# A change to a kernel

A Trainium2 kernel in Tile for eight cores. Each change is traced through the code before it is run; then its result is given, and at the end why.

## The inputs

From the reference program:

~~~python
D_MODEL = 1024
BATCH = 1
SEQ = 1024
DEPTH = 1
GRID_W = 64
CTX_LEN = 256
A_HEADS = 4
A_DK = 128
A_DV = 128
A_KW = A_HEADS * A_DK
A_VW = A_HEADS * A_DV
A_CHUNK = 16
B_WIDTH = 1024
B_HEADDIM = 64
B_HEADS = B_WIDTH // B_HEADDIM
B_GROUPS = 4
B_HPG = B_HEADS // B_GROUPS
B_STATE = 128
B_CONV = 5
B_CONV_CH = B_WIDTH + 2 * B_GROUPS * B_STATE
B_CHUNK = 128
IN_SIZES = (A_KW, A_KW, A_KW, A_VW, A_VW, B_WIDTH, B_CONV_CH, B_HEADS, B_HEADS, D_MODEL, D_MODEL)
IN_COLS = sum(IN_SIZES)
IN_SPLITS = tuple(int(s) for s in np.cumsum(IN_SIZES)[:-1])
DN_ALPHA = (2 * DEPTH) ** 0.25
DN_BETA = (8 * DEPTH) ** -0.25
LN_EPS = 1e-5
RMS_EPS = 1e-6
F_FLOOR = 1e-30
kernel_name = "hybrid_hgrn2_ssd_prefix_dit"
_first_inputs = setup_float32
_narrow_inputs = setup_float32
~~~

The reference program's inputs, by name, type and shape, before any split over the cores:

~~~text
x: bfloat16 [1, 1024, 1024]
c: bfloat16 [1, 1024]
ctx: bfloat16 [1, 256, 1024]
c_ctx: bfloat16 [1024]
w_mod: bfloat16 [1, 1024, 3072]
b_mod: bfloat16 [1, 3072]
w_in: bfloat16 [1, 1024, 7712]
a_lb_logits: bfloat16 [2, 1, 512]
a_norm_w: bfloat16 [1, 128]
b_conv_w: bfloat16 [1, 5, 2048]
b_conv_b: bfloat16 [1, 2048]
b_dt_bias: bfloat16 [1, 2, 16]
b_a_log: bfloat16 [1, 2, 16]
b_d: bfloat16 [1, 16]
b_norm_w: bfloat16 [1, 1024]
w_proj_a: bfloat16 [1, 512, 1024]
w_proj_b: bfloat16 [1, 1024, 1024]
w_out: bfloat16 [1, 1024, 1024]
ln_g: bfloat16 [1, 1024]
ln_b: bfloat16 [1, 1024]
~~~

## The kernel

This version passes the check below. Lines that stand in the diff are not repeated here, as marked.

~~~python
import math
import ml_dtypes
import numpy as np
import concourse.bass as bass
import concourse.tile as tile
from concourse import mybir
BF = mybir.dt.bfloat16
F32 = mybir.dt.float32
ACT = mybir.ActivationFunctionType
ALU = mybir.AluOpType
GROUPS = [list(range(8))]
D = 1024
ALPHA = 2.0 ** 0.25
LN_EPS = 1e-5
RMS_EPS = 1e-6
NFLOOR = -math.log(1e-30)
HS = (64, 32, 16, 8, 4, 2, 1)
C_QF, C_F, C_I, C_G, C_Z, C_X, C_B, C_C, C_DT, C_GA, C_GB = (
    0, 512, 1536, 2048, 2560, 3584, 4608, 5120, 5632, 5664, 6688)
def _tables():
    u = np.arange(128)[:, None]
    t = np.arange(128)[None, :]
    mp, ms, lm = [], [], []
    for h in HS:
        blk_t, sec_t = t // (2 * h), (t // h) % 2
        mid = blk_t * 2 * h + h
        p = np.where(sec_t == 1, (u >= mid) & (u <= t), (u > t) & (u < mid))
        s = np.where(sec_t == 0, (u >= t) & (u < mid), (u >= mid) & (u < t))
        mp.append(-1.0 * p)
        ms.append(-1.0 * s)
        lm.append(1.0 * ((u // (2 * h) == blk_t) & ((u // h) % 2 != sec_t)))
    mp.append(-1.0 * (u <= t))
    ms.append(-1.0 * (u >= t))
    lm.append(1.0 * (u == t))
    one = np.ones((128, 128))
# ... lines 36 to 42 stand in the diff
    return f(first), f(small), f(big), f(lmm)
def input_shard_spec():
    m = ("core_a", "core_b", "hbm")
    return {"w_mod": (None, None, m), "b_mod": (None, m)}
def kernel(tc, ins, outs):
    nc = tc.nc
    V, S, G, T, Y = nc.vector, nc.scalar, nc.gpsimd, nc.tensor, nc.sync
    out = outs[0]
    t_first, t_small, t_big, t_lm = (nc.inline_tensor(a, name=n) for a, n in zip(
        _tables(), ("tbl_first", "tbl_small", "tbl_big", "tbl_lm")))
    pid = nc.partition_id()
    half = pid % 2
    g = pid // 2
    x, ctx = ins["x"], ins["ctx"]
    w_in = ins["w_in"]
    def rev(ap2, n):
        dims = [list(d) for d in ap2.ap]
        st, cnt = dims[-1]
        assert cnt == n
        dims[-1] = [-st, cnt]
        return bass.AP(tensor=ap2.tensor, offset=ap2.offset + st * (n - 1), ap=dims)
    with (
        tc.sbuf_pool(name="const", bufs=1) as cp,
        tc.sbuf_pool(name="work", bufs=2) as wp,
        tc.sbuf_pool(name="over", bufs=1) as op,
        tc.psum_pool(name="ps", bufs=8) as pp,
    ):
        def X(shape, dt, name, off):
            return op.tile(shape, dt, name=name, offset=off)
        def P(shape, dt=F32):
            return pp.tile(shape, dt, tag="ps", name="ps")
        def C(shape, dt, name):
            return cp.tile(shape, dt, name=name)
        def wcols(dst, off, n, eng=Y):
            eng.dma_start(out=dst, in_=w_in[0, :, bass.ds(off, n)].rearrange("(k p) c -> p k c", p=128))
# ... lines 78 to 126 stand in the diff
        lm = C([128, 1024], BF, "lm")
        Y.dma_start(out=lm[:], in_=t_lm[:])
        Y.dma_start(out=raw[:, 64:80], in_=ins["b_d"][0:1, :].partition_broadcast(128))
        nw = C([128, 3], BF, "nw")
        Y.dma_start(out=nw[:, 0:1], in_=ins["a_norm_w"][0].unsqueeze(1))
        for j in range(2):
            Y.dma_start(out=nw[:, 1 + j:2 + j], in_=ins["b_norm_w"][0, bass.ds(256 * g + 128 * j, 128)].unsqueeze(1))
        eye = tf[:, 0:128]
        flip = C([128, 128], BF, "flip")
        V.tensor_copy(flip[:], tf[:, bass.ds(half * 128, 128)])
        ones = C([1, 512], BF, "ones")
        V.memset(ones[:], 1.0)
        sg = C([128, 16], F32, "sg")
        ccf = cc[:].rearrange("p v k -> p (v k)")
        S.activation(out=sg[:], in_=ccf, func=ACT.Exp, scale=-1.0)
        ca = C([128, 2, 8], BF, "ca")
        V.tensor_scalar(sg[:], sg[:], 1.0, None, ALU.add)
        V.reciprocal(sg[:], sg[:])
        V.tensor_mul(ca[:].rearrange("p v k -> p (v k)"), sg[:], ccf)
        pm = P([128, 6])
        for j in range(3):
            o = pm[:, 2 * j:2 * j + 2]
            for k in range(8):
                T.matmul(o, lhsT=wm[:, k, 128 * j:128 * j + 128], rhs=ca[:, :, k], start=(k == 0), stop=False)
            T.matmul(o, lhsT=bm[:, 128 * j:128 * j + 128], rhs=ones[:, 0:2], start=False, stop=True)
        mine = C([128, 6], F32, "mine")
        V.tensor_copy(mine[:], pm[:])
        mod = C([128, 8, 6], F32, "mod")
        with tc.collective(replica_groups=GROUPS, shared_outs=[mod[:]], sems=1) as cl:
            r = cl.sems[0]
            n = cl.remote_dma_broadcast_einops(mod[:], mine[:], remote_sem=r, repeat="R p f -> S p R f")
            cl.wait_inc(r, n, acquire=[mod[:]])
# ... lines 159 to 176 stand in the diff
            V.tensor_scalar(hl[:, k, :], hl[:, k, :], sc1[:, k, 0:1], modv[:, k, 0:1], ALU.mult, ALU.add)
        prow = C([128, 20], BF, "prow")
        for i, o in enumerate((16 * half, 16 - 16 * half)):
            V.tensor_copy(prow[:, 4 * i:4 * i + 4], raw[:, bass.ds(o + 4 * g, 4)])
# ... lines 181 to 213 stand in the diff
        cw2 = C([128, 2, 4, 5], F32, "cw2")
        V.tensor_copy(cw2[:, 0], pcw[:, :, 0:5])
        for j in range(5):
            V.tensor_copy(cw2[:, 1, :, j], pcw[:, :, 4 - j])
        cws = C([128, 20], F32, "cws")
        V.tensor_scalar(cws[:], cw2[:, bass.ds(half, 1)].rearrange("p o a j -> p (o a j)"), 0.5, None, ALU.mult)
        dg = X([128, 4, 5, 128], BF, "dg", 61344)
        uc = X([128, 3, 260], BF, "uc", 55424)
        ul = X([128, 4, 8, 68], BF, "ul", 56992)
        V.memset(uc[:], 0.0)
        V.memset(ul[:], 0.0)
# ... lines 225 to 239 stand in the diff
            if i < 4:
# ... lines 241 to 252 stand in the diff
            T.matmul(p[:], lhsT=cbh[:, 128 * i:128 * i + 128], rhs=ones[:, 0:256], start=False, stop=True)
# ... lines 254 to 260 stand in the diff
                T.matmul(pv, lhsT=dg[:, i, j, :], rhs=ul[:, i, :, j:j + 64], start=(j == 0), stop=False)
            T.matmul(p[:], lhsT=cbh[:, 128 * i:128 * i + 128], rhs=ones[:], start=False, stop=True)
# ... lines 263 to 327 stand in the diff
        with tc.collective(replica_groups=GROUPS, shared_outs=[allst[:]], sems=1) as cl:
# ... lines 329 to 337 stand in the diff
            for k in range(8):
                T.matmul(p[:], lhsT=hT(2 + c, k), rhs=w2[:, k, :], start=(k == 0), stop=(k == 7))
# ... lines 340 to 345 stand in the diff
            for k in range(8):
                T.matmul(p[:], lhsT=wg[:, k, 128 * i:128 * i + 128], rhs=hl[:, k, :], start=(k == 0), stop=(k == 7))
            S.activation(out=gs[:, :, i, :], in_=p[:].rearrange("p (r t) -> p r t", t=64), func=ACT.Tanh, scale=0.5)
        rg = C([128, 8, 4, 64], BF, "rg")
        with tc.collective(replica_groups=GROUPS, shared_outs=[rg[:]], sems=1) as cl:
            r = cl.sems[0]
            n = cl.remote_dma_broadcast_einops(
# ... lines 353 to 398 stand in the diff
        V.tensor_copy(dcol[64:128, :], prow[64:128, 17:20:2])
# ... lines 400 to 408 stand in the diff
                    o = p[:, l - 4 * hh, :]
                    if l == 7:
                        T.matmul(o, lhsT=kd[:, 128 * c:128 * c + 128], rhs=qT[:, 128 * c:128 * c + 128], start=True, stop=True)
                        continue
                    h = HS[l]
                    ov = o.rearrange("p (b s h) -> p b s h", s=2, h=h)
                    for d in range(2):
                        xx = E[d][:, c, l, :]
# ... lines 417 to 427 stand in the diff
            V.tensor_tensor(cb[:], p[:, 0:1, :].to_broadcast([128, 2, 128]), inc.rearrange("p (d t) -> p d t", d=2), ALU.mult)
            pl = P([128, 512])
            for d in range(2):
                rh = wp.tile([128, 4, 128], BF, name="rh")
                for h in range(4):
                    V.tensor_scalar(rh[:, h, :], inc[:, 128 * d:128 * d + 128], ma[:, 2 + c, 4 * d + h:4 * d + h + 1], None, ALU.mult)
# ... lines 434 to 463 stand in the diff
            S.activation(out=jk[:], in_=yt[:], func=ACT.Square, accum_out=ms[:, 1:2])
# ... lines 465 to 472 stand in the diff
            pt = P([128, 3, 128], BF)
            for j in range(3):
# ... lines 475 to 480 stand in the diff
            n = cl.remote_dma_broadcast_einops(
# ... lines 482 to 487 stand in the diff
        for hh in range(2):
            p = P([128, 512])
            for k in range(4):
                dk = wp.tile([128, 128], F32, name="dk")
                V.tensor_scalar(dk[:], eye, modv[:, 16 + 4 * hh + k, 0:1], 0.5, ALU.mult, ALU.mult)
# ... lines 493 to 510 stand in the diff
            a4 = ta[:].rearrange("p (m s) t -> p m s t", s=2)
# ... lines 512 to 549 stand in the diff
~~~

## The check

Each version is built for the chip and then run in the instruction-level simulator with its race detector on. The run must end, and the outputs must be finite and agree with the reference within bounds. A version can fail by a data race, a semaphore race, a deadlock, NaN or inf, wrong values, a read of memory that it has not written, or a refusal by the build. The simulator fills memory that was never written with NaN and refuses most reads of bytes that still belong to an earlier tile. Tile gives a tile its slot at its first write; tiles of one tag take their slots in the order in which the code first writes them, while other ready work may be reordered; a deadlock over slots is found when the kernel is built. The race detector takes semaphore waits and drains, with what follows from them, as order. Queue order serves between TensorE's matmuls and transposes, except in the row-tile case below; on another engine it does not order a compute instruction's write after an earlier compute instruction's read, whatever the distance. It also counts as data races, when nothing orders them, two engines on one PSUM bank and 32-partition quadrant, reads included; two matmuls from different row tiles of one tiling mode into one bank and quadrant; and two Pool instructions in which different Q7 cores both read or both write the same 16 partitions, the cores being counted from each operand's start partition. A wait on an engine's compute instruction covers its earlier compute instructions. Most reads of SBUF or PSUM bytes last written under another tensor's name are refused, padding included.

## Change 1, to the kernel above

~~~diff
--- before.py
+++ after.py
@@ -36,7 +36,7 @@
     eye = np.eye(128)
     first = np.concatenate([eye, eye[:, ::-1]], 1)
     small = np.concatenate(
-        [-1.0 * (u > t), -1.0 * (u < t), 1.0 * (u <= t), 1.0 * (u >= t), -one], 1)
+        [-1.0 * (u > t), -1.0 * (u < t), 1.0 * (u <= t), 1.0 * (u >= t), -1.0 * (u <= t), -1.0 * (u >= t), -one], 1)
     big = np.concatenate(mp + ms, 1)
     lmm = np.concatenate(lm, 1)
     f = lambda a: np.ascontiguousarray(a.astype(ml_dtypes.bfloat16))
@@ -78,49 +78,44 @@
         S.preload_act_table_set("natural_log_exp_and_others")
         cc = C([128, 2, 8], BF, "cc")
         Y.dma_start(out=cc[:, 0, :], in_=ins["c"][0].rearrange("(p k) -> p k", k=8))
-        S.dma_start(out=cc[:, 1, :], in_=ins["c_ctx"][:].rearrange("(p k) -> p k", k=8))
+        Y.dma_start(out=cc[:, 1, :], in_=ins["c_ctx"][:].rearrange("(p k) -> p k", k=8))
+        tf = C([128, 256], BF, "tf")
+        S.dma_start(out=tf[:], in_=t_first[:])
+        bm = C([1, 384], BF, "bm")
+        S.dma_start(out=bm[:], in_=ins["b_mod"][:])
         wm = X([128, 8, 384], BF, "wm", 45184)
         Y.dma_start(out=wm[:], in_=ins["w_mod"][0].rearrange("(p k) c -> p k c", k=8))
-        bm = C([1, 384], BF, "bm")
-        S.dma_start(out=bm[:], in_=ins["b_mod"][:])
-        tf = C([128, 256], BF, "tf")
-        S.dma_start(out=tf[:], in_=t_first[:])
         xc = [X([128, D], BF, f"xc{i}", 41088 + 2048 * i) for i in range(2)]
         for i in range(2):
-            S.dma_start(out=xc[i][:], in_=ctx[0, bass.ds(128 * i + half * (128 - 256 * i), 128), :])
+            Y.dma_start(out=xc[i][:], in_=ctx[0, bass.ds(128 * i + half * (128 - 256 * i), 128), :])
         xl = [X([128, D], BF, f"xl{i}", 32896 + 2048 * i) for i in range(4)]
         for i in range(4):
-            (S if i % 2 else Y).dma_start(out=xl[i][:], in_=x[0, bass.ds(128 * i + half * (896 - 256 * i), 128), :])
+            Y.dma_start(out=xl[i][:], in_=x[0, bass.ds(128 * i + half * (896 - 256 * i), 128), :])
         w1 = X([128, 8, 392], BF, "w1", 16384)
         wcols(w1[:, :, 0:128], C_I + 128 * g, 128)
-        wcols(w1[:, :, 128:132], C_DT + 16 * half + 4 * g, 4, S)
-        wcols(w1[:, :, 132:136], C_DT + 16 - 16 * half + 4 * g, 4, S)
+        wcols(w1[:, :, 128:132], C_DT + 16 * half + 4 * g, 4)
+        wcols(w1[:, :, 132:136], C_DT + 16 - 16 * half + 4 * g, 4)
         wcols(w1[:, :, 136:264], C_F + 512 * half + 128 * g, 128)
         raw = C([128, 80], BF, "raw")
         Y.dma_start(out=raw[:, 0:32], in_=ins["b_dt_bias"][:].rearrange("o d h -> o (d h)").partition_broadcast(128))
-        S.dma_start(out=raw[:, 32:64], in_=ins["b_a_log"][:].rearrange("o d h -> o (d h)").partition_broadcast(128))
+        Y.dma_start(out=raw[:, 32:64], in_=ins["b_a_log"][:].rearrange("o d h -> o (d h)").partition_broadcast(128))
         wc = X([128, 8, 640], BF, "wc", 22656)
         wcols(wc[:, :, 0:256], C_X + 256 * g, 256)
         wcols(wc[:, :, 256:384], C_B + 128 * g, 128)
-        cwr = C([6, 512], BF, "cwr")
-        for o, src, n in ((0, 256 * g, 256), (256, 1024 + 128 * g, 128), (384, 1536 + 128 * g, 128)):
-            S.dma_start(out=cwr[0:5, o:o + n], in_=ins["b_conv_w"][0, :, bass.ds(src, n)])
-        cbr = C([1, 512], BF, "cbr")
-        for o, src, n in ((0, 256 * g, 256), (256, 1024 + 128 * g, 128), (384, 1536 + 128 * g, 128)):
-            S.dma_start(out=cbr[:, o:o + n], in_=ins["b_conv_b"][:, bass.ds(src, n)])
+        tsm = C([128, 896], BF, "tsm")
+        Y.dma_start(out=tsm[:], in_=t_small[:])
+        mus = [tsm[:, 0:128], tsm[:, 128:256]]
+        inc = tsm[:, 256:512]
+        ninc = [tsm[:, 512:640], tsm[:, 640:768]]
+        neg1 = tsm[:, 768:896]
         wcols(w1[:, :, 264:392], C_F + 512 - 512 * half + 128 * g, 128)
         wcols(wc[:, :, 384:512], C_C + 128 * g, 128)
         wcols(wc[:, :, 512:640], C_QF + 128 * g, 128)
-        tsm = C([128, 640], BF, "tsm")
-        Y.dma_start(out=tsm[:], in_=t_small[:])
-        mus = [tsm[:, 0:128], tsm[:, 128:256]]
-        inc = tsm[:, 256:512]
-        neg1 = tsm[:, 512:640]
-        tb = C([128, 2, 1024], BF, "tb")
-        Y.dma_start(out=tb[:], in_=t_big[:].rearrange("p (d m) -> p d m", d=2))
         w2 = X([128, 8, 384], BF, "w2", 66464)
         wcols(w2[:, :, 0:128], C_G + 128 * g, 128)
         wcols(w2[:, :, 128:384], C_Z + 256 * g, 256)
+        tb = C([128, 2, 1024], BF, "tb")
+        Y.dma_start(out=tb[:], in_=t_big[:].rearrange("p (d m) -> p d m", d=2))
         wg = X([128, 8, 512], BF, "wg", 72608)
         wcols(wg[:, :, 0:256], C_GA + 256 * g, 256)
         wcols(wg[:, :, 256:512], C_GB + 256 * g, 256)
@@ -159,18 +154,28 @@
         modv = mod[:].rearrange("p r (j v) -> p (r j) v", v=2)
         sc1 = C([128, 8, 2], F32, "sc1")
         V.tensor_scalar(sc1[:], modv[:, 8:16, :], 1.0, None, ALU.add)
+        cwr = C([6, 512], BF, "cwr")
+        cbr = C([1, 512], BF, "cbr")
+        for o, src, n in ((0, 256 * g, 256), (256, 1024 + 128 * g, 128), (384, 1536 + 128 * g, 128)):
+            G.dma_start(out=cwr[0:5, o:o + n], in_=ins["b_conv_w"][0, :, bass.ds(src, n)])
+        for o, src, n in ((0, 256 * g, 256), (256, 1024 + 128 * g, 128), (384, 1536 + 128 * g, 128)):
+            G.dma_start(out=cbr[:, o:o + n], in_=ins["b_conv_b"][:, bass.ds(src, n)])
         hc = X([128, 8, 256], BF, "hc", 51328)
         hl = C([128, 8, 512], BF, "hl")
-        for k in range(8):
-            p = P([128, 2, 128], BF)
-            for i in range(2):
-                T.transpose(p[:, i, :], xc[i][:, 128 * k:128 * k + 128], flip[:])
-            S.copy(hc[:, k, :], p[:].rearrange("p a b -> p (a b)"))
+        for k in range(0, 8, 2):
+            p = P([128, 2, 2, 128], BF)
+            for kk_ in range(2):
+                for i in range(2):
+                    T.transpose(p[:, kk_, i, :], xc[i][:, 128 * (k + kk_):128 * (k + kk_) + 128], flip[:])
+            S.copy(hc[:, k:k + 2, :], p[:].rearrange("p k a b -> p k (a b)"))
         for k in range(8):
             p = P([128, 4, 128], BF)
             for i in range(4):
                 T.transpose(p[:, i, :], xl[i][:, 128 * k:128 * k + 128], flip[:])
-            S.copy(hl[:, k, :], p[:].rearrange("p a b -> p (a b)"))
+            if k % 2:
+                S.copy(hl[:, k, :], p[:].rearrange("p a b -> p (a b)"))
+            else:
+                V.tensor_copy(hl[:, k, :], p[:].rearrange("p a b -> p (a b)"))
         for k in range(8):
             V.tensor_scalar(hc[:, k, :], hc[:, k, :], sc1[:, k, 1:2], modv[:, k, 1:2], ALU.mult, ALU.add)
         for k in range(8):
@@ -181,33 +186,36 @@
             V.tensor_copy(prow[:, 8 + 4 * i:12 + 4 * i], raw[:, bass.ds(32 + o + 4 * g, 4)])
         ea = C([128, 8], F32, "ea")
         S.activation(out=ea[:], in_=prow[:, 8:16], func=ACT.Exp)
-        nb = C([128, 6, 256], BF, "nb")
-        kk = C([128, 6, 256], BF, "kk")
+        nb = [C([128, 6, 128], BF, "nb_p"), C([128, 6, 128], BF, "nb_s")]
+        kk = [C([128, 6, 128], BF, "kk_p"), C([128, 6, 128], BF, "kk_s")]
         vv = C([128, 6, 128], BF, "vv")
         dt = C([128, 6, 8], F32, "dt")
         ma = C([128, 6, 8], BF, "ma")
         def hT(ch, k):
             return hc[:, k, 128 * ch:128 * ch + 128] if ch < 2 else hl[:, k, 128 * (ch - 2):128 * (ch - 2) + 128]
+        def forget(f, e, e2, n8, nbo, kko):
+            V.scalar_tensor_tensor(nbo, f, -1.0, e2, ALU.mult, ALU.max)
+            V.tensor_scalar(nbo, nbo, NFLOOR, None, ALU.min)
+            S.activation(out=e, in_=nbo, func=ACT.Exp, scale=-1.0)
+            V.tensor_scalar(kko, e, -1.0, 1.0, ALU.mult, ALU.add)
         def fstage(ch):
-            n = 256 if ch >= 2 else 128
-            p = P([128, 392])
+            p = P([128, 264])
             for k in range(8):
-                T.matmul(p[:, 0:136 + n], lhsT=hT(ch, k), rhs=w1[:, k, 0:136 + n], start=(k == 0), stop=(k == 7))
+                T.matmul(p[:], lhsT=hT(ch, k), rhs=w1[:, k, 0:264], start=(k == 0), stop=(k == 7))
             y = wp.tile([128, 8], F32, name="y")
-            e = wp.tile([128, 264], F32, name="e")
-            e2 = wp.tile([128, 264], F32, name="e2")
+            e = wp.tile([128, 136], F32, name="e")
+            e2 = wp.tile([128, 136], F32, name="e2")
             V.tensor_tensor(y[:], p[:, 128:136], prow[:, 0:8], ALU.add)
             V.tensor_scalar(e[:, 0:8], y[:], 40.0, None, ALU.min)
-            V.tensor_scalar(e[:, 8:8 + n], p[:, 136:136 + n], -1.0, 40.0, ALU.mult, ALU.min)
+            V.tensor_scalar(e[:, 8:136], p[:, 136:264], -1.0, 40.0, ALU.mult, ALU.min)
             S.copy(vv[:, ch, :], p[:, 0:128])
-            S.activation(out=e[:, 0:8 + n], in_=e[:, 0:8 + n], func=ACT.Exp)
-            S.activation(out=e2[:, 0:8 + n], in_=e[:, 0:8 + n], func=ACT.Ln, bias=1.0)
+            S.activation(out=e[:], in_=e[:], func=ACT.Exp)
+            S.activation(out=e2[:], in_=e[:], func=ACT.Ln, bias=1.0)
             V.tensor_tensor(dt[:, ch, :], y[:], e2[:, 0:8], ALU.max)
             V.tensor_mul(ma[:, ch, :], dt[:, ch, :], ea[:])
-            V.scalar_tensor_tensor(nb[:, ch, 0:n], p[:, 136:136 + n], -1.0, e2[:, 8:8 + n], ALU.mult, ALU.max)
-            V.tensor_scalar(nb[:, ch, 0:n], nb[:, ch, 0:n], NFLOOR, None, ALU.min)
-            S.activation(out=e[:, 0:n], in_=nb[:, ch, 0:n], func=ACT.Exp, scale=-1.0)
-            V.tensor_scalar(kk[:, ch, 0:n], e[:, 0:n], -1.0, 1.0, ALU.mult, ALU.add)
+            forget(p[:, 136:264], e[:, 8:136], e2[:, 8:136], 8, nb[0][:, ch, :], kk[0][:, ch, :])
+        for ch in range(6):
+            fstage(ch)
         pcw = P([128, 4, 6], BF)
         for i in range(4):
             T.transpose(pcw[:, i, 0:5], cwr[0:5, 128 * i:128 * i + 128], eye[0:5, 0:5])
@@ -225,15 +233,18 @@
         for i in range(4):
             for j in range(5):
                 V.tensor_scalar(dg[:, i, j, :], eye, cws[:, 5 * i + j:5 * i + j + 1], None, ALU.mult)
-        for ch in range(6):
-            fstage(ch)
-        for i in range(3):
+        cbh = C([1, 512], BF, "cbh")
+        V.tensor_scalar(cbh[:], cbr[:], 0.5, None, ALU.mult)
+        qT = C([128, 512], BF, "qT")
+        xs = C([128, 6, 384], BF, "xs")
+        xcm = C([128, 4, 512], BF, "xcm")
+        xcc = C([128, 3, 256], BF, "xcc")
+        def up_ctx(i):
             p = P([128, 256])
             for k in range(8):
                 T.matmul(p[:], lhsT=wc[:, k, 128 * i:128 * i + 128], rhs=hc[:, k, :], start=(k == 0), stop=(k == 7))
             S.copy(uc[:, i, 2:258], p[:])
-        qT = C([128, 512], BF, "qT")
-        for i in range(5):
+        def up_lat(i):
             p = P([128, 512])
             for k in range(8):
                 T.matmul(p[:], lhsT=wc[:, k, 128 * i:128 * i + 128], rhs=hl[:, k, :], start=(k == 0), stop=(k == 7))
@@ -241,12 +252,7 @@
                 S.copy(ul[:, i, :, 2:66], p[:].rearrange("p (a b) -> p a b", b=64))
             else:
                 S.copy(qT[:], p[:])
-        xs = C([128, 6, 384], BF, "xs")
-        xcm = C([128, 4, 512], BF, "xcm")
-        xcc = C([128, 3, 256], BF, "xcc")
-        cbh = C([1, 512], BF, "cbh")
-        V.tensor_scalar(cbh[:], cbr[:], 0.5, None, ALU.mult)
-        for i in range(3):
+        def conv_ctx(i):
             p = P([128, 256])
             for j in range(5):
                 T.matmul(p[:], lhsT=dg[:, i, j, :], rhs=uc[:, i, j:j + 256], start=(j == 0), stop=False)
@@ -254,7 +260,7 @@
             th = wp.tile([128, 512], BF, name="th")
             S.activation(out=th[:, 0:256], in_=p[:], func=ACT.Tanh)
             V.scalar_tensor_tensor(xcc[:, i, :], th[:, 0:256], 1.0, p[:], ALU.add, ALU.mult)
-        for i in range(4):
+        def conv_lat(i):
             p = P([128, 512])
             pv = p[:].rearrange("p (a b) -> p a b", b=64)
             for j in range(5):
@@ -263,65 +269,76 @@
             th = wp.tile([128, 512], BF, name="th")
             S.activation(out=th[:], in_=p[:], func=ACT.Tanh)
             V.scalar_tensor_tensor(xcm[:, i, :], th[:], 1.0, p[:], ALU.add, ALU.mult)
-        for ch in range(6):
+        def flipx(ch):
             p = P([128, 384], BF)
             for i in range(3):
                 src = xcc[:, i, 128 * ch:128 * ch + 128] if ch < 2 else xcm[:, i, 128 * (ch - 2):128 * (ch - 2) + 128]
                 T.transpose(p[:, 128 * i:128 * i + 128], src, eye)
-            S.copy(xs[:, ch, :], p[:])
-        bT, cT = xcm[:, 2, :], xcm[:, 3, :]
+            V.tensor_copy(xs[:, ch, :], p[:])
+        for i in range(3):
+            up_ctx(i)
+        for i in range(3):
+            up_lat(i)
+        decF = C([128, 152], F32, "decF")
+        ps = P([128, 150])
+        for d in range(2):
+            a = ma[:, :, 4 * d:4 * d + 4]
+            T.matmul(ps[:, 24 * d:24 * d + 24], lhsT=ninc[d], rhs=a, start=True, stop=True)
+            T.matmul(ps[:, 48 + 24 * d:72 + 24 * d], lhsT=mus[d], rhs=a, start=True, stop=True)
+        T.matmul(ps[:, 96:144], lhsT=neg1, rhs=ma[:].rearrange("p c a -> p (c a)"), start=True, stop=True)
+        for ch in range(6):
+            T.matmul(ps[:, 144 + ch:145 + ch], lhsT=nb[0][:, ch, :], rhs=neg1[:, 0:1], start=True, stop=True)
+        S.activation(out=decF[:, 0:150], in_=ps[:], func=ACT.Exp)
+        ecum = lambda d, ch: decF[:, 24 * d + 4 * ch:24 * d + 4 * ch + 4]
+        tot = lambda d, ch, h: decF[:, 96 + 8 * ch + 4 * d + h:97 + 8 * ch + 4 * d + h]
+        dsa = C([128, 2, 6, 4], F32, "dsa")
+        V.tensor_tensor(dsa[:], dt[:].rearrange("p c (d h) -> p d c h", d=2),
+                        decF[:, 48:96].rearrange("p (d c h) -> p d c h", d=2, c=6), ALU.mult)
+        kh = [C([128, 6, 128], BF, "kh_p"), C([128, 6, 128], BF, "kh_s")]
+        def khat(d, a, b):
+            p = P([128, 512])
+            n = 128 * (b - a)
+            T.matmul(p[:, 0:n], lhsT=mus[d], rhs=nb[d][:, a:b, :].rearrange("p c k -> p (c k)"), start=True, stop=True)
+            eu = wp.tile([128, 512], BF, name="eu")
+            S.activation(out=eu[:, 0:n], in_=p[:, 0:n], func=ACT.Exp)
+            V.tensor_mul(kh[d][:, a:b, :].rearrange("p c k -> p (c k)"), kk[d][:, a:b, :].rearrange("p c k -> p (c k)"), eu[:, 0:n])
+        xw = [C([128, 6, 4, 64], BF, "xw_p"), C([128, 6, 4, 64], BF, "xw_s")]
+        def scale_x(dst, a, b, f):
+            V.tensor_tensor(dst, xs[:, a:b, 0:256].rearrange("p c (h e) -> p c h e", h=4),
+                            f.unsqueeze(3).to_broadcast([128, b - a, 4, 64]), ALU.mult)
+        def update(ch, d):
+            pu = P([128, 384])
+            T.matmul(pu[:, 0:128], lhsT=kh[d][:, ch, :], rhs=vv[:, ch, :], start=True, stop=True)
+            T.matmul(pu[:, 128:384], lhsT=xs[:, ch, 256:384], rhs=xw[d][:, ch].rearrange("p h e -> p (h e)"), start=True, stop=True)
+            return pu
         ST = [C([128, 384], F32, "stp"), C([128, 384], F32, "sts")]
         stb = C([128, 2, 4, 384], BF, "stb")
-        dec = C([128, 6, 24], F32, "dec")
-        deca = C([128, 6, 2], F32, "deca")
-        uu = C([128, 6, 2, 384], BF, "uu")
-        xd = C([128, 4, 2, 256], BF, "xd")
-        def ustage(ch):
-            lat = ch >= 2
-            nd = 2 if lat else 1
-            ps = P([128, 26])
-            for d in range(2):
-                a = ma[:, ch, 4 * d:4 * d + 4]
-                T.matmul(ps[:, 4 * d:4 * d + 4], lhsT=tb[:, d, 896:1024], rhs=a, start=True, stop=True)
-                T.matmul(ps[:, 8 + 4 * d:12 + 4 * d], lhsT=mus[d], rhs=a, start=True, stop=True)
-            T.matmul(ps[:, 16:24], lhsT=neg1, rhs=ma[:, ch, :], start=True, stop=True)
-            for d in range(nd):
-                T.matmul(ps[:, 24 + d:25 + d], lhsT=nb[:, ch, 128 * d:128 * d + 128], rhs=neg1[:, 0:1], start=True, stop=True)
-            S.activation(out=dec[:, ch, :], in_=ps[:, 0:24], func=ACT.Exp)
-            S.activation(out=deca[:, ch, 0:nd], in_=ps[:, 24:24 + nd], func=ACT.Exp)
-            pe = P([128, 256])
-            for d in range(nd):
-                T.matmul(pe[:, 128 * d:128 * d + 128], lhsT=mus[d], rhs=nb[:, ch, 128 * d:128 * d + 128], start=True, stop=True)
-            eu = wp.tile([128, 256], BF, name="eu")
-            S.activation(out=eu[:, 0:128 * nd], in_=pe[:, 0:128 * nd], func=ACT.Exp)
-            kh = wp.tile([128, 256], BF, name="kh")
-            V.tensor_mul(kh[:, 0:128 * nd], kk[:, ch, 0:128 * nd], eu[:, 0:128 * nd])
-            ds_ = wp.tile([128, 8], F32, name="ds")
-            V.tensor_mul(ds_[:], dt[:, ch, :], dec[:, ch, 8:16])
-            for d in range(nd):
-                xw = wp.tile([128, 4, 64], BF, name="xw")
-                V.tensor_tensor(xw[:], xs[:, ch, 0:256].rearrange("p (h e) -> p h e", h=4),
-                                ds_[:, 4 * d:4 * d + 4].unsqueeze(2).to_broadcast([128, 4, 64]), ALU.mult)
-                if lat:
-                    V.tensor_tensor(xd[:, ch - 2, d, :].rearrange("p (h e) -> p h e", h=4),
-                                    xs[:, ch, 0:256].rearrange("p (h e) -> p h e", h=4),
-                                    dt[:, ch, 4 * d:4 * d + 4].unsqueeze(2).to_broadcast([128, 4, 64]), ALU.mult)
-                pu = P([128, 384])
-                T.matmul(pu[:, 0:128], lhsT=kh[:, 128 * d:128 * d + 128], rhs=vv[:, ch, :], start=True, stop=True)
-                T.matmul(pu[:, 128:384], lhsT=xs[:, ch, 256:384], rhs=xw[:].rearrange("p h e -> p (h e)"), start=True, stop=True)
-                S.copy(uu[:, ch, d, :], pu[:])
-        def advance(ch, d):
+        def advance(ch, d, u, da):
             s = ST[d]
             if ch >= 2:
-                V.tensor_copy(stb[:, d, ch - 2, :], s[:])
-            V.scalar_tensor_tensor(s[:, 0:128], s[:, 0:128], deca[:, ch, d:d + 1], uu[:, ch, d, 0:128], ALU.mult, ALU.add)
-            sb = s[:, 128:384].rearrange("p (h e) -> p h e", h=4)
-            V.tensor_tensor(sb, sb, dec[:, ch, 16 + 4 * d:20 + 4 * d].unsqueeze(2).to_broadcast([128, 4, 64]), ALU.mult)
-            V.tensor_tensor(s[:, 128:384], s[:, 128:384], uu[:, ch, d, 128:384], ALU.add)
+                S.copy(stb[:, d, ch - 2, :], s[:])
+            V.scalar_tensor_tensor(s[:, 0:128], s[:, 0:128], da, u[:, 0:128], ALU.mult, ALU.add)
+            for h in range(4):
+                sl = slice(128 + 64 * h, 192 + 64 * h)
+                V.scalar_tensor_tensor(s[:, sl], s[:, sl], tot(d, ch, h), u[:, sl], ALU.mult, ALU.add)
         V.memset(ST[0][:], 0.0)
-        for ch in range(6):
-            ustage(ch)
-            advance(ch, 0)
+        for i in range(3):
+            conv_ctx(i)
+        khat(0, 0, 2)
+        flipx(0)
+        flipx(1)
+        scale_x(xw[0][:, 0:2], 0, 2, dsa[:, 0, 0:2, :])
+        for i in range(3):
+            conv_lat(i)
+        khat(0, 2, 6)
+        for ch in range(2):
+            advance(ch, 0, update(ch, 0), decF[:, 144 + ch:145 + ch])
+        for a in (2, 4):
+            flipx(a)
+            flipx(a + 1)
+            scale_x(xw[0][:, a:a + 2], a, a + 2, dsa[:, 0, a:a + 2, :])
+            for ch in (a, a + 1):
+                advance(ch, 0, update(ch, 0), decF[:, 144 + ch:145 + ch])
         fin = C([128, 384], BF, "fin")
         V.tensor_copy(fin[:], ST[0][:])
         allst = C([128, 8, 384], BF, "allst")
@@ -329,9 +346,37 @@
             r = cl.sems[0]
             n = cl.remote_dma_broadcast_einops(allst[:], fin[:], remote_sem=r, repeat="R p f -> S p R f")
             cl.wait_inc(r, n, acquire=[allst[:]])
+        pf = P([128, 4, 128])
+        for c in range(4):
+            for k in range(8):
+                T.matmul(pf[:, c, :], lhsT=hT(2 + c, k), rhs=w1[:, k, 264:392], start=(k == 0), stop=(k == 7))
+        pff = pf[:].rearrange("p c k -> p (c k)")
+        fe = C([128, 512], F32, "fe")
+        fe2 = C([128, 512], F32, "fe2")
+        V.tensor_scalar(fe[:], pff, -1.0, 40.0, ALU.mult, ALU.min)
+        S.activation(out=fe[:], in_=fe[:], func=ACT.Exp)
+        S.activation(out=fe2[:], in_=fe[:], func=ACT.Ln, bias=1.0)
+        forget(pff, fe[:], fe2[:], 0, nb[1][:, 2:6, :].rearrange("p c k -> p (c k)"), kk[1][:, 2:6, :].rearrange("p c k -> p (c k)"))
+        up_lat(4)
+        up_lat(3)
+        khat(1, 2, 6)
+        scale_x(xw[1][:, 2:6], 2, 6, dsa[:, 1, 2:6, :])
+        ps2 = P([128, 4])
+        for c in range(4):
+            T.matmul(ps2[:, c:c + 1], lhsT=nb[1][:, 2 + c, :], rhs=neg1[:, 0:1], start=True, stop=True)
+        das = C([128, 4], F32, "das")
+        S.activation(out=das[:], in_=ps2[:], func=ACT.Exp)
+        us = C([128, 4, 384], F32, "us")
+        for c in range(4):
+            S.copy(us[:, c, :], update(2 + c, 1)[:])
+        conv_lat(3)
+        bT, cT = xcm[:, 2, :], xcm[:, 3, :]
+        xd = C([128, 2, 4, 256], BF, "xd")
+        for d in range(2):
+            scale_x(xd[:, d].rearrange("p c (h e) -> p c h e", h=4), 2, 6, dt[:, 2:6, 4 * d:4 * d + 4])
         V.tensor_copy(ST[1][:], allst[:, bass.ds(2 * g + 1 - half, 1), :].rearrange("p o f -> p (o f)"))
         for c in (3, 2, 1, 0):
-            advance(2 + c, 1)
+            advance(2 + c, 1, us[:, c, :], das[:, c:c + 1])
         sag = C([128, 4, 384], BF, "sag")
         for c in range(4):
             p = P([128, 384])
@@ -340,6 +385,34 @@
             th = wp.tile([128, 512], BF, name="th")
             S.activation(out=th[:, 0:384], in_=p[:], func=ACT.Tanh, scale=0.5)
             V.scalar_tensor_tensor(sag[:, c, :], th[:, 0:384], 1.0, p[:], ALU.add, ALU.mult)
+        nwf = C([128, 3], F32, "nwf")
+        V.tensor_scalar(nwf[:], nw[:], 0.5, None, ALU.mult)
+        E = [X([128, 4, 8, 128], BF, "e_p", 0), X([128, 4, 8, 128], BF, "e_s", 8192)]
+        kT = [C([128, 512], BF, "kt_p"), C([128, 512], BF, "kt_s")]
+        kd = C([128, 512], BF, "kd")
+        for d in range(2):
+            p = P([128, 4, 128], BF)
+            for c in range(4):
+                T.transpose(p[:, c, :], kk[d][:, 2 + c, :], eye)
+            S.copy(kT[d][:], p[:].rearrange("p a b -> p (a b)"))
+        V.tensor_add(kd[:], kT[0][:], kT[1][:])
+        for d in range(2):
+            for hh in range(2):
+                for c in range(4):
+                    p = P([128, 4, 128])
+                    T.matmul(p[:].rearrange("p a b -> p (a b)"), lhsT=nb[d][:, 2 + c, :],
+                             rhs=tb[:, d, 512 * hh:512 * hh + 512], start=True, stop=True)
+                    S.activation(out=E[d][:, c, 4 * hh:4 * hh + 4, :], in_=p[:], func=ACT.Exp)
+                for l in range(4 * hh, 4 * hh + 4):
+                    if l == 7:
+                        V.tensor_tensor(E[d][:, :, 7, :], E[d][:, :, 7, :], qT[:].rearrange("p (c t) -> p c t", c=4), ALU.mult)
+                        continue
+                    h = HS[l]
+                    ev = E[d][:, :, l, :].rearrange("p c (b s h) -> p c b s h", s=2, h=h)
+                    for sd in range(2):
+                        src = qT if (sd == 1) == (d == 0) else kT[d]
+                        sv = src[:].rearrange("p (c b s h) -> p c b s h", c=4, s=2, h=h)
+                        V.tensor_tensor(ev[:, :, :, sd, :], ev[:, :, :, sd, :], sv[:, :, :, sd, :], ALU.mult)
         gs = C([128, 8, 4, 64], BF, "gs")
         for i in range(4):
             p = P([128, 512])
@@ -353,46 +426,6 @@
                 rg[:].rearrange("p r i t -> p r (i t)"), gs[:].rearrange("p r i t -> p r (i t)"),
                 remote_sem=r, rearrange="R p S f -> S p R f")
             cl.wait_inc(r, n, acquire=[rg[:]])
-        wpa = X([128, 4, D], BF, "wpa", 51328)
-        wpb = X([128, 8, D], BF, "wpb", 16384)
-        wo = X([128, 8, D], BF, "wo", 32896)
-        Y.dma_start(out=wpa[:], in_=ins["w_proj_a"][0].rearrange("(k p) c -> p k c", p=128))
-        Y.dma_start(out=wpb[:], in_=ins["w_proj_b"][0].rearrange("(k p) c -> p k c", p=128))
-        Y.dma_start(out=wo[:], in_=ins["w_out"][0].rearrange("(k p) c -> p k c", p=128))
-        lng = X([128, D], BF, "lng", 59520)
-        lnb = X([128, D], BF, "lnb", 61568)
-        Y.dma_start(out=lng[:], in_=ins["ln_g"][0:1, :].partition_broadcast(128))
-        Y.dma_start(out=lnb[:], in_=ins["ln_b"][0:1, :].partition_broadcast(128))
-        xr = X([128, D], BF, "xr", 63616)
-        Y.dma_start(out=xr[0:64, :], in_=x[0, bass.ds(64 * pid, 64), :])
-        Y.dma_start(out=xr[64:128, :], in_=x[0, bass.ds(960 - 64 * pid, 64), :])
-        nwf = C([128, 3], F32, "nwf")
-        V.tensor_scalar(nwf[:], nw[:], 0.5, None, ALU.mult)
-        E = [X([128, 4, 8, 128], BF, "e_p", 0), X([128, 4, 8, 128], BF, "e_s", 8192)]
-        kT = [C([128, 512], BF, "kt_p"), C([128, 512], BF, "kt_s")]
-        kd = C([128, 512], BF, "kd")
-        for c in range(4):
-            for d in range(2):
-                for hh in range(2):
-                    p = P([128, 4, 128])
-                    T.matmul(p[:].rearrange("p a b -> p (a b)"), lhsT=nb[:, 2 + c, 128 * d:128 * d + 128],
-                             rhs=tb[:, d, 512 * hh:512 * hh + 512], start=True, stop=True)
-                    S.activation(out=E[d][:, c, 4 * hh:4 * hh + 4, :], in_=p[:], func=ACT.Exp)
-        for d in range(2):
-            p = P([128, 4, 128], BF)
-            for c in range(4):
-                T.transpose(p[:, c, :], kk[:, 2 + c, 128 * d:128 * d + 128], eye)
-            S.copy(kT[d][:], p[:].rearrange("p a b -> p (a b)"))
-        V.tensor_add(kd[:], kT[0][:], kT[1][:])
-        for d in range(2):
-            for l, h in enumerate(HS):
-                ev = E[d][:, :, l, :].rearrange("p c (b s h) -> p c b s h", s=2, h=h)
-                for sd in range(2):
-                    src = qT if (sd == 1) == (d == 0) else kT[d]
-                    sv = src[:].rearrange("p (c b s h) -> p c b s h", c=4, s=2, h=h)
-                    eng = V
-                    eng.tensor_tensor(ev[:, :, :, sd, :], ev[:, :, :, sd, :], sv[:, :, :, sd, :], ALU.mult)
-            V.tensor_tensor(E[d][:, :, 7, :], E[d][:, :, 7, :], qT[:].rearrange("p (c t) -> p c t", c=4), ALU.mult)
         V.tensor_copy(prow[:, 16:20], raw[:, bass.ds(64 + 4 * g, 4)])
         dcol = C([128, 2], F32, "dcol")
         V.tensor_copy(dcol[0:64, :], prow[0:64, 16:20:2])
@@ -400,9 +433,8 @@
         dgd = C([128, 2, 128], BF, "dgd")
         for j in range(2):
             V.tensor_scalar(dgd[:, j, :], eye, dcol[:, j:j + 1], None, ALU.mult)
-        ysend = C([128, 8, 3, 64], BF, "ysend")
-        for c in range(4):
-            sm = wp.tile([128, 8, 128], BF, name="sm")
+        def pre(c):
+            sm = wp.tile([128, 8, 128], BF, name="sm", bufs=4)
             for hh in range(2):
                 p = P([128, 4, 128])
                 for l in range(4 * hh, 4 * hh + 4):
@@ -417,11 +449,6 @@
                         T.matmul(ov[:, :, 1 - d, :], lhsT=xx, rhs=xx.rearrange("p (b s h) -> p b s h", s=2, h=h)[:, :, 1 - d, :],
                                  start=True, stop=True)
                 V.tensor_tensor(sm[:, 4 * hh:4 * hh + 4, :], p[:], lm[:, 512 * hh:512 * hh + 512].rearrange("p (a b) -> p a b", a=4), ALU.mult)
-            po = P([128, 128])
-            for l in range(8):
-                T.matmul(po[:], lhsT=sm[:, l, :], rhs=vv[:, 2 + c, :], start=(l == 0), stop=False)
-            for d in range(2):
-                T.matmul(po[:], lhsT=E[d][:, c, 7, :], rhs=stb[:, d, c, 0:128], start=False, stop=(d == 1))
             p = P([128, 2, 128])
             T.matmul(p[:, 0, :], lhsT=bT[:, 128 * c:128 * c + 128], rhs=cT[:, 128 * c:128 * c + 128], start=True, stop=True)
             cb = wp.tile([128, 2, 128], BF, name="cb")
@@ -434,30 +461,36 @@
                 T.matmul(pl[:], lhsT=mus[d], rhs=rh[:].rearrange("p h t -> p (h t)"), start=(d == 0), stop=(d == 1))
             L = wp.tile([128, 4, 128], BF, name="L")
             S.activation(out=L[:].rearrange("p h t -> p (h t)"), in_=pl[:], func=ACT.Exp)
-            W = wp.tile([128, 2, 4, 128], BF, name="W")
+            W = wp.tile([128, 2, 4, 128], BF, name="W", bufs=4)
             for d in range(2):
                 V.tensor_tensor(W[:, d], L[:], cb[:, d:d + 1, :].to_broadcast([128, 4, 128]), ALU.mult)
+            return sm, W
+        ysend = C([128, 8, 3, 64], BF, "ysend")
+        def post(c, sm, W):
+            po = P([128, 128])
+            for l in range(8):
+                T.matmul(po[:], lhsT=sm[:, l, :], rhs=vv[:, 2 + c, :], start=(l == 0), stop=False)
+            for d in range(2):
+                T.matmul(po[:], lhsT=E[d][:, c, 7, :], rhs=stb[:, d, c, 0:128], start=False, stop=(d == 1))
+            pi = P([128, 2, 256])
+            for d in range(2):
+                T.matmul(pi[:, d, :], lhsT=cT[:, 128 * c:128 * c + 128], rhs=stb[:, d, c, 128:384], start=True, stop=True)
+            yi = wp.tile([128, 2, 256], BF, name="yi")
+            for d in range(2):
+                V.tensor_tensor(yi[:, d].rearrange("p (h e) -> p h e", h=4), pi[:, d].rearrange("p (h e) -> p h e", h=4),
+                                ecum(d, 2 + c).unsqueeze(2).to_broadcast([128, 4, 64]), ALU.mult)
             py = P([128, 256])
             for j in range(2):
                 T.matmul(py[:, 128 * j:128 * j + 128], lhsT=xcm[:, j, 128 * c:128 * c + 128], rhs=dgd[:, j, :],
                          start=(j == 0), stop=False)
             for h in range(4):
                 for d in range(2):
-                    T.matmul(py[:, 64 * h:64 * h + 64], lhsT=W[:, d, h, :], rhs=xd[:, c, d, 64 * h:64 * h + 64],
-                             start=False, stop=(h == 3 and d == 1))
-            pi = P([128, 2, 256])
+                    T.matmul(py[:, 64 * h:64 * h + 64], lhsT=W[:, d, h, :], rhs=xd[:, d, c, 64 * h:64 * h + 64],
+                             start=False, stop=False)
             for d in range(2):
-                T.matmul(pi[:, d, :], lhsT=cT[:, 128 * c:128 * c + 128], rhs=stb[:, d, c, 128:384], start=True, stop=True)
-            yi = wp.tile([128, 8, 64], BF, name="yi")
-            V.tensor_tensor(yi[:], pi[:].rearrange("p d (h e) -> p (d h) e", h=4),
-                            dec[:, 2 + c, 0:8].unsqueeze(2).to_broadcast([128, 8, 64]), ALU.mult)
-            yf = yi[:].rearrange("p (d h) e -> p d (h e)", d=2)
+                T.matmul(py[:], lhsT=eye, rhs=yi[:, d, :], start=False, stop=(d == 1))
             yt = wp.tile([128, 256], F32, name="yt")
-            V.tensor_tensor(yt[:], yf[:, 0, :], yf[:, 1, :], ALU.add)
-            V.tensor_tensor(yt[:], yt[:], py[:], ALU.add)
-            V.tensor_tensor(yt[:], yt[:], sag[:, c, 128:384], ALU.mult)
-            if c == 0:
-                S.preload_act_table_set("natural_log_exp_and_others")
+            V.tensor_tensor(yt[:], py[:], sag[:, c, 128:384], ALU.mult)
             ms = wp.tile([128, 2], F32, name="ms")
             jk = wp.tile([128, 256], BF, name="jk")
             S.activation(out=jk[:, 0:128], in_=po[:], func=ACT.Square, accum_out=ms[:, 0:1])
@@ -465,8 +498,8 @@
             rs = wp.tile([128, 2], F32, name="rs")
             V.tensor_scalar(rs[:, 0:1], ms[:, 0:1], 1.0 / 128, RMS_EPS, ALU.mult, ALU.add)
             V.tensor_scalar(rs[:, 1:2], ms[:, 1:2], 1.0 / 1024, RMS_EPS, ALU.mult, ALU.add)
-            S.activation(out=rs[:], in_=rs[:], func=ACT.Ln)
-            S.activation(out=rs[:], in_=rs[:], func=ACT.Exp, scale=-0.5)
+            S.activation(out=rs[:], in_=rs[:], func=ACT.Sqrt)
+            V.reciprocal(rs[:], rs[:])
             yn = wp.tile([128, 3, 128], BF, name="yn")
             V.scalar_tensor_tensor(yn[:, 0, :], po[:], rs[:, 0:1], sag[:, c, 0:128], ALU.mult, ALU.mult)
             V.tensor_scalar(yn[:, 1:3, :].rearrange("p a b -> p (a b)"), yt[:], rs[:, 1:2], None, ALU.mult)
@@ -475,6 +508,9 @@
                 T.transpose(pt[:, j, :], yn[:, j, :], eye)
                 S.activation(out=ysend[:, 2 * c:2 * c + 2, j, :], in_=pt[:, j, :].rearrange("p (r t) -> p r t", r=2),
                              func=ACT.Copy, scale=nwf[:, j:j + 1])
+        pres = {c: pre(c) for c in (3, 2, 1, 0)}
+        for c in (3, 2, 1, 0):
+            post(c, *pres[c])
         ry = C([128, 8, 3, 64], BF, "ry")
         with tc.collective(replica_groups=GROUPS, shared_outs=[ry[:]], sems=1) as cl:
             r = cl.sems[0]
@@ -482,6 +518,19 @@
                 ry[:].rearrange("p r i t -> p r (i t)"), ysend[:].rearrange("p r i t -> p r (i t)"),
                 remote_sem=r, rearrange="R p S f -> S p R f")
             cl.wait_inc(r, n, acquire=[ry[:]])
+        wo = X([128, 8, D], BF, "wo", 32896)
+        wpb = X([128, 8, D], BF, "wpb", 16384)
+        wpa = X([128, 4, D], BF, "wpa", 51328)
+        Y.dma_start(out=wo[:], in_=ins["w_out"][0].rearrange("(k p) c -> p k c", p=128))
+        Y.dma_start(out=wpb[:], in_=ins["w_proj_b"][0].rearrange("(k p) c -> p k c", p=128))
+        Y.dma_start(out=wpa[:], in_=ins["w_proj_a"][0].rearrange("(k p) c -> p k c", p=128))
+        lng = X([128, D], BF, "lng", 59520)
+        lnb = X([128, D], BF, "lnb", 61568)
+        Y.dma_start(out=lng[:], in_=ins["ln_g"][0:1, :].partition_broadcast(128))
+        Y.dma_start(out=lnb[:], in_=ins["ln_b"][0:1, :].partition_broadcast(128))
+        xr = X([128, D], BF, "xr", 63616)
+        Y.dma_start(out=xr[0:64, :], in_=x[0, bass.ds(64 * pid, 64), :])
+        Y.dma_start(out=xr[64:128, :], in_=x[0, bass.ds(960 - 64 * pid, 64), :])
         onef = X([128, 128], F32, "onef", 78752)
         V.memset(onef[:], 1.0)
         grow = X([128, D], F32, "grow", 66464)
@@ -493,18 +542,21 @@
                 T.matmul(p[:, 128 * k:128 * k + 128], lhsT=onef[:], rhs=dk[:], start=True, stop=True)
             S.copy(grow[:, 512 * hh:512 * hh + 512], p[:])
         mT = X([128, 2, 4, 128], BF, "mT", 76704)
+        pw = [P([128, 512]), P([128, 512])]
         for j in range(2):
             pa, pb = P([128, 4, 128]), P([128, 4, 128])
             for m in range(4):
                 cs = slice(128 * (2 * m + j), 128 * (2 * m + j) + 128)
                 for kg in range(4):
                     T.matmul(pa[:, m, :], lhsT=wpa[:, kg, cs], rhs=ry[:, 2 * kg:2 * kg + 2, 0, :], start=(kg == 0), stop=(kg == 3))
+            for m in range(4):
+                cs = slice(128 * (2 * m + j), 128 * (2 * m + j) + 128)
                 for kg in range(4):
                     for jj in range(2):
                         T.matmul(pb[:, m, :], lhsT=wpb[:, 2 * kg + jj, cs], rhs=ry[:, 2 * kg:2 * kg + 2, 1 + jj, :],
                                  start=(kg == 0 and jj == 0), stop=(kg == 3 and jj == 1))
-            ta = X([128, 8, 64], F32, "ta", 79264)
-            tb2 = X([128, 8, 64], F32, "tb2", 81312)
+            ta = X([128, 8, 64], BF, f"ta{j}", 79264 + 2048 * j)
+            tb2 = X([128, 8, 64], BF, f"tb2{j}", 80288 + 2048 * j)
             v8 = lambda a: a[:].rearrange("p m (s t) -> p (m s) t", s=2)
             V.scalar_tensor_tensor(ta[:], rg[:, :, j, :], 1.0, v8(pa), ALU.add, ALU.mult)
             V.scalar_tensor_tensor(tb2[:], rg[:, :, 2 + j, :], 1.0, v8(pb), ALU.add, ALU.mult)
@@ -512,38 +564,41 @@
             b4 = tb2[:].rearrange("p (m s) t -> p m s t", s=2)
             V.tensor_tensor(mT[:, j, :, 0:64], a4[:, :, 0, :], b4[:, :, 0, :], ALU.add)
             V.tensor_tensor(rev(mT[:, j, :, 64:128], 64), a4[:, :, 1, :], b4[:, :, 1, :], ALU.add)
+        for j in range(2):
+            for hh in range(2):
+                for m in range(4):
+                    T.matmul(pw[hh][:], lhsT=mT[:, j, m, :], rhs=wo[:, 2 * m + j, 512 * hh:512 * hh + 512],
+                             start=(j == 0 and m == 0), stop=(j == 1 and m == 3))
         res = X([128, D], F32, "res", 70560)
-        st = C([128, 2, 6], F32, "st")
-        for hh in range(2):
-            p = P([128, 512])
-            n = 0
-            for j in range(2):
-                for m in range(4):
-                    T.matmul(p[:], lhsT=mT[:, j, m, :], rhs=wo[:, 2 * m + j, 512 * hh:512 * hh + 512], start=(n == 0), stop=(n == 7))
-                    n += 1
-            sl = slice(512 * hh, 512 * hh + 512)
-            V.tensor_tensor(res[:, sl], p[:], grow[:, sl], ALU.mult)
+        st = C([128, 4, 6], F32, "st")
+        for q in range(4):
+            sl = slice(256 * q, 256 * q + 256)
+            V.tensor_tensor(res[:, sl], pw[q // 2][:, 256 * (q % 2):256 * (q % 2) + 256], grow[:, sl], ALU.mult)
             V.scalar_tensor_tensor(res[:, sl], xr[:, sl], ALPHA, res[:, sl], ALU.mult, ALU.add)
-            V.bn_stats(st[:, hh, :], res[:, sl])
+            V.bn_stats(st[:, q, :], res[:, sl])
         mv = C([128, 2], F32, "mv")
         V.bn_aggr(mv[:], st[:])
         rstd = C([128, 2], F32, "rstd")
         V.tensor_scalar(rstd[:, 0:1], mv[:, 1:2], LN_EPS, None, ALU.add)
-        S.activation(out=rstd[:, 0:1], in_=rstd[:, 0:1], func=ACT.Ln)
-        S.activation(out=rstd[:, 0:1], in_=rstd[:, 0:1], func=ACT.Exp, scale=-0.5)
+        S.activation(out=rstd[:, 0:1], in_=rstd[:, 0:1], func=ACT.Sqrt)
+        V.reciprocal(rstd[:, 0:1], rstd[:, 0:1])
         V.scalar_tensor_tensor(rstd[:, 1:2], mv[:, 0:1], -1.0, rstd[:, 0:1], ALU.mult, ALU.mult)
         fo = X([128, D], BF, "fo", 74656)
+        xn = X([128, D], BF, "xn", 83360)
+        every = X([128, 8, D], BF, "every", 0)
+        for q in range(4):
+            sl = slice(256 * q, 256 * q + 256)
+            S.activation(out=xn[:, sl], in_=res[:, sl], func=ACT.Identity, scale=rstd[:, 0:1], bias=rstd[:, 1:2])
+            V.tensor_tensor(xn[:, sl], xn[:, sl], lng[:, sl], ALU.mult)
+            V.tensor_tensor(fo[:, sl], xn[:, sl], lnb[:, sl], ALU.add)
+        ov = out[0]
+        with tc.collective(replica_groups=GROUPS, shared_outs=[every[:]], sems=2) as cl:
+            for hh in range(2):
+                sl = slice(512 * hh, 512 * hh + 512)
+                n = cl.remote_dma_broadcast_einops(every[:, :, sl], fo[:, sl], remote_sem=cl.sems[hh], repeat="R p f -> S p R f")
+                cl.wait_inc(cl.sems[hh], n, acquire=[every[:, :, sl]])
         for hh in range(2):
             sl = slice(512 * hh, 512 * hh + 512)
-            S.activation(out=res[:, sl], in_=res[:, sl], func=ACT.Identity, scale=rstd[:, 0:1], bias=rstd[:, 1:2])
-            V.tensor_tensor(res[:, sl], res[:, sl], lng[:, sl], ALU.mult)
-            V.tensor_tensor(fo[:, sl], res[:, sl], lnb[:, sl], ALU.add)
-        every = X([128, 8, D], BF, "every", 0)
-        with tc.collective(replica_groups=GROUPS, shared_outs=[every[:]], sems=1) as cl:
-            r = cl.sems[0]
-            n = cl.remote_dma_broadcast_einops(every[:], fo[:], remote_sem=r, repeat="R p f -> S p R f")
-            cl.wait_inc(r, n, acquire=[every[:]])
-        ov = out[0]
-        Y.dma_start(out=ov[0:512, :].rearrange("(r p) d -> p r d", p=64), in_=every[0:64, :, :])
-        for r8 in range(8):
-            (S if r8 % 2 else Y).dma_start(out=ov[960 - 64 * r8:1024 - 64 * r8, :], in_=every[64:128, r8, :])
+            Y.dma_start(out=ov[0:512, sl].rearrange("(r p) d -> p r d", p=64), in_=every[0:64, :, sl])
+            for r8 in range(8):
+                (S if r8 % 2 else Y).dma_start(out=ov[960 - 64 * r8:1024 - 64 * r8, sl], in_=every[64:128, r8, sl])
~~~

### Trace

1. Hunks in order.
 - `small` gains two 128-column tables; `tsm` goes from 640 to 896 columns, adding `ninc`.
 - Load queues are reordered; `cwr`/`cbr` loads move to `G` after the first collective.
 - `hc` transposes are packed two k per bank; `hl` copies alternate S and V.
 - `nb`/`kk` are split into two `[128, 6, 128]` tiles; `forget` is added; `fstage` covers one direction only.
 - The conv, projection and flip loops become functions.
 - `ustage` becomes `decF`, `dsa`, `khat`, `scale_x`, `update`, with new const tiles `kh`, `xw`, `us`, `fe`, `fe2`, `das`; `uu`, `dec`, `deca` go.
 - E moves before `gs`; the `wpa`/`wpb`/`wo` loads move after the `ry` collective.
 - The chunk loop becomes `pre`/`post`, with `sm` and `W` at `bufs=4`.
 - The tail gets bf16 `ta{j}`/`tb2{j}`, `pw`, quarter-width stats, `xn` at 83360, Sqrt, and a two-semaphore collective.

2. Do the tables line up? `ninc[0] = tsm[:, 512:640]` holds `-1.0 * (u <= t)`, equal to the last `mp`. `ninc[1]` holds `-1.0 * (u >= t)`, the last `ms`. `neg1 = tsm[:, 768:896]` is `-one`: five tables of 128 plus two make 896. The shape agrees with the load.

3. `decF` indices. For d=0 `ps[:, 0:24]`, for d=1 `ps[:, 24:48]`, each column 4*ch+h; `ecum` reads `24 * d + 4 * ch`. The `mus` blocks sit at 48:72 and 72:96, and `dsa` reads 48:96 as (d c h). The `neg1` block is 96:144 in order 8*ch+a; `tot(1, 5, 3)` is 96+40+4+3=143. The `nb` sums take 144 to 149, and Exp writes 0:150, so columns 150 and 151 are unwritten; no line reads them. Each matmul there is a complete group, so a later `start=True` clears bits only and leaves data.

4. Uninitialised halves: `nb[1]` and `kk[1]` are written at chunks 2:6 only. `khat(1, 2, 6)`, the `kk[d][:, 2 + c, :]` transposes and the E matmuls read 2 to 5. `xw[1]` and `kh[1]` likewise, since `update(2 + c, 1)` starts at 2. `xs[:, 2:6]` is complete before `scale_x(xw[1]...)`, because `flipx` ran for 0 to 5. `xcm[:, 3, :]` comes from `conv_lat(3)`, after `up_lat(3)` fills `ul[:, 3]`; `cT` is first used in `pre`. Nothing here reads unwritten bytes.

5. `py` in `post`: the j=0 matmul starts and clears the bank's bits; j=1 overwrites columns 128:256, then W products and the two `eye` matmuls over all 256 columns accumulate. The Trainium skill's PSUM page gives exactly this rule: without `first_mm`, a clear bit overwrites and a set one adds. The sum replaces the former `yt` adds, with `yi` rounded to bf16 as before.

6. Slots. `pres` keeps four `sm` and four `W` alive before any `post` reads them. Calls run c=3, 2, 1, 0, so four slots are taken; `bufs=4` holds them all. `cb`, `L`, `rh` are consumed inside `pre`, so two suffice. For PSUM, `pw` is created before `pa`/`pb` but first written after both j passes; at most four `pa`/`pb` plus two `pw` are needed out of eight. No slot cycle appears.

7. Overlays: `wo` 32896 to 49280 covers `xl`, `xc`, `wm`; `wpb` 16384 to 32768 covers `w1` and `wc`, whose last readers (the `pf` matmuls, `up_lat(3)`) are earlier in the code. `every` at 0 replaces E after `post`. `ta0` 79264, `tb20` 80288, `ta1` 81312, `tb21` 82336 take 1024 bytes each and end at 83360; `xn` runs to 85408. These are disjoint where live together.

8. Does everything still fit? Growth is large, and every allocation is printed, so the bytes per partition are added, tiles rounded to 32.
 - Const up to `sc1`: `cc` 32, `tf` 512, `bm` 768, `tsm` 1792, `raw` 160, `tb` 4096, `lm` 2048, `nw` 32, `flip` 256, `ones` 1024, `sg` 64, `ca` 32, `mine` 32, `mod` 192, `sc1` 64: 11104.
 - `cwr` and `cbr` 2048, `hl` 8192, `prow` 64, `ea` 32: 21440.
 - `nb` 3072, `kk` 3072, `vv` 1536, `dt` 192, `ma` 96: 29408.
 - `cw2` 160, `cws` 96, `cbh` 1024, `qT` 1024, `xs` 4608, `xcm` 4096, `xcc` 1536: 41952.
 - `decF` 608, `dsa` 96, `kh` 3072, `xw` 6144, `ST` 3072, `stb` 6144, `fin` 768, `allst` 6144: 68000.
 - `fe` and `fe2` 4096, `das` 32, `us` 6144, `xd` 4096, `sag` 3072, `nwf` 32: 85472.
 - `kT` 2048, `kd` 1024, `gs` 4096, `rg` 4096, `dcol` 32, `dgd` 512, `ysend` 3072, `ry` 3072, the last three 160: about 103584.
 - Work: `y` 64, `e` and `e2` 2176, `th` 2048, `eu` 2048, `sm` 4×2048=8192, `cb` 1024, `rh` 2048, `L` 2048, `W` 4×2048=8192, `yi` 2048, `yt` 2048, `ms`/`rs` 128, `jk` 1024, `yn` 1536, `dk` 1024: 35648.
 - Over: highest end 85408.
 Sum: 103584 + 35648 + 85408 = 224640.

9. Against what limit? The Trainium skill's SBUF page gives 224 KiB active per partition, of which about 208 KiB (212992) are usable once the 16 KiB descriptor scratch is set aside. 224640 exceeds 212992 by 11648, far more than any rounding above. Could the passing version exceed it too? It lacks `kh`, `xw`, `us`, `fe`, `fe2`, `das`, `decF`, `dsa` (20192) and 512 of `tsm`, but has `uu` 9216, `dec` 576 and `deca` 64, so const is about 92736. Its work pool, with two-slot `sm` and `W` but wider `e`/`e2` and work-pool `kh`/`xw`, is about 30592; its overlay ends at 83360. That totals about 206688, under the limit by 6304. The two totals straddle 212992. Bytes do not come back during the run: const tiles have one name each and `bufs=1`, and overlays are placed by hand. Only a smaller scratch would admit 224640.

10. Remaining tail: `st` has four groups of 256, equal counts for `bn_aggr`. Sqrt then `V.reciprocal` gives the same factor as the Ln/Exp pair. The last collective uses separate `cl.sems[hh]` for two disjoint column halves, so one half's increments cannot meet the other's wait. `G.dma_start` for `cwr` copies bf16 to bf16 with no cast and no PSUM operand.

11. Weighing: data flow, PSUM groups, slots and semaphores close on the printed lines. The space sum does not: `us`, `xw`, `fe`, `fe2` and the doubled `sm` and `W` carry the allocation past the usable 208 KiB. This would be met before any instruction runs. The forecast is a build refusal for lack of SBUF space; the doubt is whether the full 16 KiB scratch is reserved here.

Verdict before the run: the build refuses it (chance of passing: 36 in 100).

### Result

The version was refused by the build.

~~~text
ValueError: Not enough space for pool "over" with 83.40625 kb per partition, max_allocated=0 in MemoryType.SB. There was 71.78125 kb per partition left
Pool allocated at kernel.py:79
~~~

## Trying a fix

Steps 8 and 9 found it: "over" needs 83.40625 KiB (85408 bytes, set by `xn`) and 71.78125 remain, a shortage of 11904 bytes. Moving `kh`, `xw`, `fe` and `fe2` beneath `E` frees 13312; unlike `us`, none makes `E` wait for `allst`.

~~~diff
--- before.py
+++ after.py
@@ -295,5 +295,5 @@
         V.tensor_tensor(dsa[:], dt[:].rearrange("p c (d h) -> p d c h", d=2),
                         decF[:, 48:96].rearrange("p (d c h) -> p d c h", d=2, c=6), ALU.mult)
-        kh = [C([128, 6, 128], BF, "kh_p"), C([128, 6, 128], BF, "kh_s")]
+        kh = [X([128, 6, 128], BF, "kh_p", 4096), X([128, 6, 128], BF, "kh_s", 5632)]
         def khat(d, a, b):
             p = P([128, 512])
@@ -303,5 +303,5 @@
             S.activation(out=eu[:, 0:n], in_=p[:, 0:n], func=ACT.Exp)
             V.tensor_mul(kh[d][:, a:b, :].rearrange("p c k -> p (c k)"), kk[d][:, a:b, :].rearrange("p c k -> p (c k)"), eu[:, 0:n])
-        xw = [C([128, 6, 4, 64], BF, "xw_p"), C([128, 6, 4, 64], BF, "xw_s")]
+        xw = [X([128, 6, 4, 64], BF, "xw_p", 7168), X([128, 6, 4, 64], BF, "xw_s", 10240)]
         def scale_x(dst, a, b, f):
             V.tensor_tensor(dst, xs[:, a:b, 0:256].rearrange("p c (h e) -> p c h e", h=4),
@@ -352,6 +352,6 @@
                 T.matmul(pf[:, c, :], lhsT=hT(2 + c, k), rhs=w1[:, k, 264:392], start=(k == 0), stop=(k == 7))
         pff = pf[:].rearrange("p c k -> p (c k)")
-        fe = C([128, 512], F32, "fe")
-        fe2 = C([128, 512], F32, "fe2")
+        fe = X([128, 512], F32, "fe", 0)
+        fe2 = X([128, 512], F32, "fe2", 2048)
         V.tensor_scalar(fe[:], pff, -1.0, 40.0, ALU.mult, ALU.min)
         S.activation(out=fe[:], in_=fe[:], func=ACT.Exp)
~~~

The six tiles fill bytes 0 to 13312 of "over" without overlapping each other, and every last use precedes the first write of `E` in the code, so Tile can order the reuse without a cycle. The pool's end stays at 85408 against 86816 then left, a margin of 1408 bytes. The risk is a second fault that the refusal hid, in the new schedule, the `bufs=4` tiles or the split last collective; none shows on the printed lines. Chance of passing: 80 in 100.

The patched version passed the check.

The run confirms that the pools now fit and that no second fault shows; the patched version was not run on a chip. The patch cures the fault for the check: `over` asks the same, `const` asks less, and nothing is silenced. It gives up some overlap: `E` may overwrite the shared bytes only after the last uses of `fe`, `fe2`, `kh` and `xw`. `us` is another candidate, at the price that the try names. No move was tested alone.

## Why change 1 failed

All SBUF pools open together share what is left per partition, a rule that the message bears out; the base of about 208 KiB is from the SBUF page of the Trainium skill. Before the change smaller `const` and `work` pools and a lower end of `over` kept the sum beneath it. Hand-placed tiles may share bytes when Tile orders their uses; `const` tiles, each with its own name, share none.

On a chip. The build refuses this version, so no program exists and nothing reaches a chip.

The trace in hindsight. The forecast was right. Steps 8 and 9 decided it: the overlay end of 85408 is exact, and the predicted excess of 11648 stands against 11904.

Step 8 is false at "`dsa` 96": `[128, 2, 6, 4]` in F32 is 192, so `const` is 103680, not 103584, the sum is 224736 and step 9's excess is 11744. Its "every allocation is printed" holds, since each mark in the kernel points to lines that stand in the diff; 160 bytes stay unexplained.

Step 9's "const is about 92736" is 32 too high: the old `st` is 64 bytes, not 96, so 92704, total 206656 and spare 6336. Its 20192 is 20288, again by `dsa`, which cancels there. Step 7's "covers" is loose: `wo` ends inside `wm` and `wpb` inside `wc`, which changes nothing.

The result settles the doubt over the 16 KiB scratch: 73504 left agrees with it reserved. The patched version passed, which bears out steps 3 to 6 and 10 as far as the check goes: the refusal hid no second fault.

To carry over. When a change adds const tiles, raises `bufs` or extends a hand-placed overlay, add all SBUF pools open together in bytes against about 208 KiB per partition, and do the same for the passing version as a control.
